# A change to a kernel

A Trainium2 kernel in Tile. Each change is traced through the code before it is run; then its result is given, and at the end why.

## The inputs

From the reference program:

~~~python
D_MODEL = 1024
BATCH = 1
SEQ = 1024
DEPTH = 2
HEAD_DIM = 64
BLOCK = 128
DIFF_HEADS = 6
DIFF_QK_DIM = HEAD_DIM // 2
DIFF_V_DIM = HEAD_DIM
DIFF_WIDTH = DIFF_HEADS * DIFF_V_DIM
GMLP_GROUPS = 4
GMLP_GROUP_DIM = 64
GMLP_WIDTH = GMLP_GROUPS * GMLP_GROUP_DIM
CHUNK = 128
SWA_HEADS = 6
SWA_KV_HEADS = 2
SWA_GROUP = SWA_HEADS // SWA_KV_HEADS
SWA_WIDTH = SWA_HEADS * HEAD_DIM
WINDOW = 128
MIX_WIDTH = DIFF_WIDTH + GMLP_WIDTH + SWA_WIDTH
IN_SIZES = (DIFF_HEADS * 2 * DIFF_QK_DIM, DIFF_HEADS * 2 * DIFF_QK_DIM, DIFF_WIDTH,
            GMLP_WIDTH, GMLP_WIDTH,
            SWA_WIDTH, SWA_KV_HEADS * HEAD_DIM, SWA_KV_HEADS * HEAD_DIM)
IN_WIDTH = 384 + 384 + 384 + 256 + 256 + 384 + 128 + 128
D_FF = ((-(-8 * D_MODEL // 3) + 255) // 256) * 256
PLE_DIM = 256
N_ATTN_HEADS = DIFF_HEADS + SWA_HEADS
ALIBI_MAX_EXP = 8.0
EPS = 1e-6
NEG_INF = -1e30
kernel_name = 'hybrid_parallel_group_encoder_block'
_drawn_inputs = setup_inputs
def setup_inputs(seed: int = 0) -> dict:
    key = jax.random.key(seed)
    ks = jax.random.split(key, 24)
    def nrm(k, shape, scale):
        return jax.random.normal(k, shape, jnp.float32) * scale
    def gain(k, shape):
        return 1.0 + 0.05 * jax.random.normal(k, shape, jnp.float32)
    L = DEPTH
    return {
        'x': nrm(ks[0], (BATCH, SEQ, D_MODEL), 1.0),
        'p': nrm(ks[1], (DEPTH, BATCH, SEQ, PLE_DIM), 1.0),
        'g_pre_mix': gain(ks[2], (L, D_MODEL)),
        'w_in': nrm(ks[3], (L, D_MODEL, IN_WIDTH), D_MODEL ** -0.5),
        'lam_q1': nrm(ks[4], (L, DIFF_QK_DIM), 0.1),
        'lam_k1': nrm(ks[5], (L, DIFF_QK_DIM), 0.1),
        'lam_q2': nrm(ks[6], (L, DIFF_QK_DIM), 0.1),
        'lam_k2': nrm(ks[7], (L, DIFF_QK_DIM), 0.1),
        'g_diff_sub': gain(ks[8], (L, DIFF_V_DIM)),
        'gmlp_ln_g': gain(ks[9], (L, GMLP_WIDTH)),
        'gmlp_ln_b': nrm(ks[10], (L, GMLP_WIDTH), 0.02),
        'w_spatial': nrm(ks[11], (L, GMLP_GROUPS, CHUNK, CHUNK), CHUNK ** -0.5),
        'b_spatial': gain(ks[12], (L, GMLP_GROUPS, CHUNK)),
        'swa_sinks': nrm(ks[13], (L, SWA_HEADS), 0.5),
        'w_out': nrm(ks[14], (L, MIX_WIDTH, D_MODEL), MIX_WIDTH ** -0.5),
        'g_post_mix': gain(ks[15], (L, D_MODEL)),
        'g_pre_ffn': gain(ks[16], (L, D_MODEL)),
        'w_ffn_in': nrm(ks[17], (L, D_MODEL, 2 * D_FF), D_MODEL ** -0.5),
        'w_ffn_out': nrm(ks[18], (L, D_FF, D_MODEL), D_FF ** -0.5),
        'g_post_ffn': gain(ks[19], (L, D_MODEL)),
        'w_ple_up': nrm(ks[20], (L, PLE_DIM, D_MODEL), PLE_DIM ** -0.5),
        'w_ple_gate': nrm(ks[21], (L, D_MODEL, D_MODEL), D_MODEL ** -0.5),
        'g_ple_gate': gain(ks[22], (L, D_MODEL)),
        'g_ple_post': gain(ks[23], (L, D_MODEL)),
    }
def setup_inputs(seed=0):
    import zlib
    import numpy as np
    out = dict(_drawn_inputs(seed))
    spreads = {}
    factors = {'lam_q2': 7.857, 'gmlp_ln_b': 5.204, 'swa_sinks': 5.932, 'g_ple_gate': 4.39}
    for name, (base, spread) in spreads.items():
        noise = np.random.default_rng([zlib.crc32(name.encode()), seed]).standard_normal(out[name].shape)
        drawn = base * np.exp(spread * noise) if base else spread * noise
        out[name] = __import__('jax').numpy.asarray(drawn.astype(out[name].dtype))
    for name, factor in factors.items():
        out[name] = (out[name] * factor).astype(out[name].dtype)
    return out
~~~

## The kernel

This version passes the check below. Parts that the changes do not touch are left out, as marked.

~~~python
import math
from contextlib import ExitStack
import numpy as np
import concourse.bass as bass
import concourse.tile as tile
from concourse import mybir
from concourse.masks import make_identity
from concourse._compat import with_exitstack
F32 = mybir.dt.float32
F32R = mybir.dt.float32r
F16 = mybir.dt.float16
BF16 = mybir.dt.bfloat16
# ... lines 13 to 15 left out
AX = mybir.AxisListType
P = 128
DM = 1024
S = 1024
NT = S // P
KT = DM // P
DEPTH = 2
HD = 64
DH = 6
SH = 6
GROUPS = 4
DFF = 2816
ND = DFF // P
PLE = 256
EPS = 1e-6
BIG = 1e32
HUGE = 3.0e38
C_AQ, C_AK, C_AV, C_BU, C_BV, C_CQ, C_CK, C_CV = 0, 384, 768, 1152, 1408, 1664, 2048, 2176
SLOPES = [float(np.exp2(np.float32(-8.0) * np.float32(k) / np.float32(12.0))) for k in range(1, 13)]
SWA_SLOPES, DIFF_SLOPES = SLOPES[:SH], SLOPES[SH:]
SCORE_BANKS = (0, 2)
PROJ_BANKS = (5, 6, 7)
AV_BANKS = (6, 7)
PT_BANKS = (4, 5)
FILL = "q03RrQ21"
FILL_FIRST = 5
STACK_AT = {11: (2,), 20: (3, 4, 5)}
WIDE_P = set(range(2, 28, 3)) | set(range(28, 38))
# ... lines 44 to 50 stand in the diff
    tc: tile.TileContext,
    x, p, g_pre_mix, w_in, lam_q1, lam_k1, lam_q2, lam_k2, g_diff_sub,
    gmlp_ln_g, gmlp_ln_b, w_spatial, b_spatial, swa_sinks, w_out, g_post_mix,
    g_pre_ffn, w_ffn_in, w_ffn_out, g_post_ffn, w_ple_up, w_ple_gate,
    g_ple_gate, g_ple_post, out,
):
    nc = tc.nc
    sb = ctx.enter_context(tc.tile_pool(name="sb", bufs=1))
    psp = ctx.enter_context(tc.tile_pool(name="ps", bufs=1, space=bass.MemoryType.PSUM))
    drp = ctx.enter_context(tc.tile_pool(name="dr", bufs=1, space=bass.MemoryType.DRAM))
    uid = [0]
    def nm(s):
        uid[0] += 1
        return f"{s}_{uid[0]}"
    def new(tag, shape, dt=F32):
        return sb.tile(shape, dt, tag=tag, name=nm(tag), bufs=BUFS[tag])
    def stat(k):
        if spos[0] + k > 256:
            spos[0] = 0
        spos[0] += k
        return stats[:, spos[0] - k : spos[0]]
    banks = psp.tile([P, 8, 512], F32, name="banks")
    stamp, held = list(range(8)), set()
    def pick(starts, width, hold):
        ok = [i for i in starts if not held & set(range(i, i + width))]
        i = min(ok, key=lambda j: max(stamp[j : j + width]))
        for j in range(i, i + width):
            stamp[j] = max(stamp) + 1
            if hold:
                held.add(j)
        return i
    def pbank2(hold=False):
        i = pick(SCORE_BANKS, 2, hold)
        return banks[:, i : i + 2]
    def pbank(among=range(4, 8), hold=False):
        i = pick(among, 1, hold)
        b = banks[:, i]
        bank_of[id(b)] = (i, b)
        return b
    bank_of = {}
    def pfree(b):
# ... lines 92 to 99 stand in the diff
    make_identity(nc, ident)
    neghalf = sb.tile([P, 8], F32, name="neghalf")
    nc.vector.memset(neghalf, -0.5)
    dist = sb.tile([P, 1920], F16, name="dist")
    wtab = sb.tile([P, 384], BF16, name="wtab")
    qscale = sb.tile([P, 8], F32, name="qscale")
    for j in range(3):
        for g in range(2):
            rows = slice(64 * g, 64 * g + 64)
            nc.vector.memset(qscale[rows, j : j + 1], -(32.0 ** -0.5) / DIFF_SLOPES[2 * j + g])
            nc.vector.memset(qscale[rows, 4 + j : 5 + j], -(64.0 ** -0.5) / SWA_SLOPES[j + 3 * g])
# ... lines 111 to 116 stand in the diff
    def split(hi, lo, src, eng):
        nc.scalar.activation(hi, src, AF.Copy)
        eng.tensor_tensor(lo, src, hi.bitcast(F32), op=ALU.subtract)
    def pair(tag):
        if tag in "WF":
# ... lines 122 to 139 stand in the diff
        r = stat(k)
        nc.gpsimd.tensor_tensor(r, v, neghalf[:, :k], op=ALU.pow)
        return r
    def norm(dst, src, junk, g):
        ss = stat(1)
# ... lines 145 to 182 stand in the diff
        for hf in range(2):
            pr = new(tags[hf], [P, 4, PLE])
            nc.sync.dma_start(pr, p[l, 0, hf * 512 : (hf + 1) * 512, :].rearrange("(t p) c -> p t c", p=P))
            for k in range(2):
                pp = pbank()
                for t in range(4):
                    nc.tensor.transpose(pp[:, t * P : (t + 1) * P], pr[:, t, k * P : (k + 1) * P], ident)
                hi = pT[k][0][:, hf * 512 : (hf + 1) * 512]
# ... lines 191 to 197 stand in the diff
        for hf in range(2):
            pe = pbank()
            for k in range(2):
                for a, b in ((0, 0), (0, 1), (1, 0)):
                    nc.tensor.matmul(pe, pT[k][a][:, t * P : (t + 1) * P], wup[k][b][:, hf * 512 : (hf + 1) * 512],
                                     start=(k == 0 and a == 0 and b == 0), stop=(k == 1 and a == 1))
            nc.scalar.activation(ev[:, hf], pe, AF.Copy)
        nc.sync.dma_start(e_d[l][t], ev)
    def load_wb(l, k):
        win = w_in[l]
        rows = slice(k * P, (k + 1) * P)
        return unit("W" if k < 6 else "F", lambda r: [
# ... lines 210 to 222 stand in the diff
        ti = new("P", [P, 1024], I32)
        nc.gpsimd.iota(ti[:, :960], pattern=[[-1, 960]], base=896 - 960 * c, channel_multiplier=1)
        nc.scalar.activation(dist[:, 960 * c : 960 * c + 960], ti[:, :960], AF.Abs)
    tw = new("P", [P, 1024])
    nc.vector.tensor_copy(tw[:, :384], dist[:, 768:1152])
    nc.gpsimd.affine_select(out=tw[:, :384], in_=tw[:, :384], pattern=[[-1, 384]], compare_op=ALU.is_ge,
                            fill=BIG, base=256, channel_multiplier=1)
    nc.gpsimd.affine_select(out=tw[:, :384], in_=tw[:, :384], pattern=[[1, 384]], compare_op=ALU.is_ge,
                            fill=BIG, base=0, channel_multiplier=-1)
    nc.vector.tensor_copy(wtab, tw[:, :384])
    for l in range(DEPTH):
        lam_init = 0.8 - 0.6 * math.exp(-0.3 * l)
        win = w_in[l]
        lay = sb.tile([P, 288], F32, tag="lay", name=nm("lay"), bufs=BUFS["lay"])
        gsub = lay[:, 0:64]
        sinks, nsink = lay[:, 64:70], lay[:, 72:78]
        bsp = lay[:, 80:84]
        nlam = lay[:, 84:85]
        lams = lay[:, 96:224].rearrange("p (a b) -> p a b", b=32)
        nc.sync.dma_start(gsub, g_diff_sub[l : l + 1, :].to_broadcast([P, 64]))
        nc.sync.dma_start(sinks, swa_sinks[l : l + 1, :].to_broadcast([P, 6]))
        nc.sync.dma_start(bsp, b_spatial[l].rearrange("g t -> t g"))
        for i, a in enumerate((lam_q1, lam_q2, lam_k1, lam_k2)):
            nc.sync.dma_start(lams[:, i], a[l : l + 1, :].to_broadcast([P, 32]))
        nc.vector.tensor_scalar(gsub, gsub, 1.0 - lam_init, None, op0=ALU.mult)
        nc.vector.tensor_scalar(nsink, sinks, -1.0, None, op0=ALU.mult)
        lp, le = lay[:, 224:288].rearrange("p (a b) -> p a b", b=32), lay[:, 88:90]
        nc.vector.tensor_tensor(lp, lams[:, 0:2], lams[:, 2:4], op=ALU.mult)
        nc.vector.tensor_reduce(le, lp, axis=AX.X, op=ALU.add)
        nc.scalar.activation(le, le, AF.Exp)
        nc.vector.tensor_tensor(nlam, le[:, 1:2], le[:, 0:1], op=ALU.subtract)
        nc.vector.tensor_scalar(nlam, nlam, -lam_init, None, op0=ALU.add)
        mixp = new("P", [P, 1024])
        wsT, lng, lnb = mixp[:, 0:512], mixp[:, 512:768], mixp[:, 768:1024]
        wsr = new("raw", [P, 1024])
        nc.sync.dma_start(wsr[:, :512].rearrange("t (g s) -> t g s", s=P), w_spatial[l].rearrange("g t s -> t g s"))
        nc.sync.dma_start(lng, gmlp_ln_g[l : l + 1, :].to_broadcast([P, 256]))
        nc.sync.dma_start(lnb, gmlp_ln_b[l : l + 1, :].to_broadcast([P, 256]))
        pw = pbank()
        for g in range(GROUPS):
            nc.tensor.transpose(pw[:, g * P : (g + 1) * P], wsr[:, g * P : (g + 1) * P], ident)
        nc.scalar.activation(wsT, pw, AF.Copy)
# ... lines 265 to 288 stand in the diff
                ps = pbank(PROJ_BANKS)
                cols_mm(ps, w, hf)
                st = new("G", [P, 2, 512], F32R)
                hi, lo = st[:, 0], st[:, 1]
                if qk == 0:
                    sc = qscale[:, j : j + 1]
                    nc.scalar.activation(hi, ps, AF.Copy, scale=sc)
                    nc.vector.scalar_tensor_tensor(lo, ps, sc, hi.bitcast(F32), op0=ALU.mult, op1=ALU.subtract)
                else:
                    nc.scalar.activation(hi, ps, AF.Copy)
                    nc.vector.tensor_tensor(lo, ps, hi.bitcast(F32), op=ALU.subtract)
# ... lines 300 to 306 stand in the diff
                def pieces(r):
                    rv = r.rearrange("p (k c) -> p k c", c=P)
                    return [(rv[:, :, 64 * g : 64 * g + 64],
                             win[:, C_CQ + 64 * (b + 3 * g) : C_CQ + 64 * (b + 3 * g) + 64]
                             .rearrange("(k p) c -> p k c", p=P)) for g in range(2)]
                w = unit("F", pieces, nc.vector)
            else:
                w = cols_unit("F", win, C_CK)
            for hf in range(2):
# ... lines 316 to 322 stand in the diff
                    if hf == 0:
                        ck.append(new("W", [P, 2, S])[:, 0])
                    nc.scalar.activation(ck[0][:, hf * 512 : (hf + 1) * 512], ps, AF.Copy)
                yield
        def swa(t, b):
            k0, k1 = max(0, t - 1), min(NT, t + 2)
            nk = k1 - k0
            off = (k0 - t + 1) * P
            n = nk * P
            nmx, ssum = stat(2), stat(2)
            pr = new("G", [P, 2, 512])
            sc2 = pbank2()
            for g in range(2):
                h = b + 3 * g
                sc = sc2[:, g]
                rows = slice(64 * g, 64 * g + 64)
                nc.tensor.matmul(sc[:, :n], c_view(t, b)[rows], ck[0][rows, k0 * P : k1 * P],
                                 start=True, stop=True)
            for g in range(2):
                h = b + 3 * g
                sc = sc2[:, g]
                pg = pr[:, g, :n]
                nc.vector.tensor_tensor_reduce(pg, sc[:, :n], wtab[:, off : off + n], SWA_SLOPES[h],
                                               nsink[:, h : h + 1], ALU.add, ALU.min, nmx[:, g : g + 1])
                nc.scalar.activation(pg, pg, AF.Exp, bias=nmx[:, g : g + 1], scale=-1.0, accum_out=ssum[:, g : g + 1])
            es = stat(2)
            nc.vector.tensor_tensor(es, nmx, sinks[:, b : b + 4 : 3], op=ALU.add)
            nc.scalar.activation(es, es, AF.Exp)
            yield
            po = pbank(AV_BANKS, hold=True)
            for g in range(2):
                pt = pbank(PT_BANKS)
                for j in range(nk):
                    nc.tensor.transpose(pt[:, j * P : (j + 1) * P], pr[:, g, j * P : (j + 1) * P], ident)
                pT_ = new("PT", [P, 512])
                nc.scalar.activation(pT_[:, :n], pt[:, :n], AF.Copy)
                for j in range(nk):
                    nc.tensor.matmul(po[64 * g : 64 * g + 64, 0:P],
                                     vt(k0 + j, 384 + 64 * g, 64), pT_[:, j * P : (j + 1) * P],
                                     start=(j == 0), stop=(j == nk - 1))
            nc.vector.tensor_tensor(ssum, ssum, es, op=ALU.add)
            rd = stat(2)
            nc.vector.reciprocal(rd, ssum)
            oT = new("O", [P, P])
            nc.scalar.activation(oT, po[:, 0:P], AF.Copy)
            pb = po[:, 256:384]
            nc.tensor.transpose(pb, oT, ident)
            nc.vector.tensor_tensor(c_view(t, b).rearrange("p (g d) -> p g d", g=2), pb.rearrange("p (g d) -> p g d", g=2),
# ... lines 371 to 379 stand in the diff
                for i2 in range(2):
                    src = bass.AP(base.tensor, base.offset + (0 if qk == 0 else S * i2),
                                  [[S if qk == 0 else 0, 2], [2 * S, 32], [1, S]])
                    nc.sync.dma_start(dst[64 * i2 : 64 * i2 + 64, qk].bitcast(F32), src)
            return dst
        def diff(h, t, slots, i):
            nmx, s = stat(2), stat(2)
            if i not in WIDE_P:
                pr = [new("P", [P, 1024]) for _ in range(2)]
            else:
                pw = new("W", [P, 2, 1024])
                pr = [pw[:, 0], pw[:, 1]]
            for c in range(2):
                sc = pbank2()
                for hf in range(2):
                    nc.tensor.matmul(sc[:, hf], slots[c][:, 0, t * P : (t + 1) * P],
                                     slots[c][:, 1, hf * 512 : (hf + 1) * 512], start=True, stop=True)
                pc = pr[c]
                nc.vector.tensor_tensor_reduce(pc, sc.rearrange("p a b -> p (a b)"),
                                               dist[:, 896 - 128 * t : 1920 - 128 * t], DIFF_SLOPES[h], HUGE,
                                               ALU.add, ALU.min, nmx[:, c : c + 1])
                nc.scalar.activation(pc, pc, AF.Exp, bias=nmx[:, c : c + 1], scale=-1.0, accum_out=s[:, c : c + 1])
            yield
            r = stat(2)
            nc.vector.reciprocal(r, s)
            cc = stat(1)
            nc.vector.tensor_scalar(cc, r[:, 1:2], s[:, 0:1], nlam, op0=ALU.mult, op1=ALU.mult)
            if i % 2:
                nc.gpsimd.tensor_scalar(pr[1], pr[1], cc, 1.0, op0=ALU.mult, op1=ALU.mult)
                nc.gpsimd.tensor_tensor(pr[0], pr[0], pr[1], op=ALU.add)
            else:
                nc.vector.scalar_tensor_tensor(pr[0], pr[1], cc, pr[0], op0=ALU.mult, op1=ALU.add)
            po = pbank(AV_BANKS, hold=True)
            for hf in range(2):
                pt = pbank(PT_BANKS)
                for j in range(4):
                    c0 = (hf * 4 + j) * P
                    nc.tensor.transpose(pt[:, j * P : (j + 1) * P], pr[0][:, c0 : c0 + P], ident)
                pT_ = new("PT", [P, 512])
                nc.scalar.activation(pT_, pt, AF.Copy)
                for j in range(4):
                    kt = hf * 4 + j
                    col = slice(64 * (kt % 2), 64 * (kt % 2) + 64)
                    nc.tensor.matmul(po[col, 0:P], vt(kt, 64 * h, 64), pT_[:, j * P : (j + 1) * P],
                                     start=(kt < 2), stop=(kt >= NT - 2))
            oT = new("O", [P, P])
# ... lines 426 to 432 stand in the diff
                nc.vector.tensor_scalar(y, pb[:, 0:64], r[:, 0:1], None, op0=ALU.mult)
            nc.vector.scalar_tensor_tensor(y, pb[:, 64:128], r[:, 0:1], y, op0=ALU.mult, op1=ALU.add)
# ... lines 435 to 441 stand in the diff
            ss = stat(6)
            nc.vector.tensor_reduce(ss, sv, axis=AX.X, op=ALU.add)
# ... lines 444 to 451 stand in the diff
                if k < 5:
                    wo.append(rows_unit("F" if k < 2 else "W", w_out[l], k, nc.gpsimd))
                else:
                    wo.append(unit("W", lambda r: [(r[64 * g : 64 * g + 64],
                                                       w_out[l, 640 + 64 * (k - 5) + 192 * g :
                                                             704 + 64 * (k - 5) + 192 * g, :]) for g in range(2)], nc.gpsimd))
        def mix_out(t):
# ... lines 459 to 475 stand in the diff
            for g in gens:
# ... lines 477 to 487 stand in the diff
        slots = {h: [stack(h, 0), stack(h, 1)] for h in range(2)}
        fill = chain([(proj_c(int(c)) if c in "0123" else proj_qk(1 + "qrQR".index(c) // 2, "qrQR".index(c) % 2, "F"))
                      for c in FILL])
        for _ in range(FILL_FIRST):
            next(fill)
        seq = [(h, t) for h in (0, 1, 2, 3) for t in range(NT)]
        seq += [(h, t) for t in range(NT) for h in (4, 5)]
        pend, spend = [], []
        ns, nf = 0, FILL_FIRST
        for i in range(len(seq) + 2):
            if i < len(seq):
                h, t = seq[i]
                for hh in STACK_AT.get(i, ()):
                    slots[hh] = [stack(hh, 0), stack(hh, 1)]
                if i == GAINS_AT:
                    gpm = gain("G", g_post_mix, l)
                    gpf = gain("G", g_pre_ffn, l)
                g = diff(h, t, slots[h], i)
                next(g)
                pend.append((g, h, t))
                if i >= WO_AT:
                    load_wo(1)
                while nf < min(16, FILL_FIRST + 0.558 * (i + 1)):
                    next(fill)
                    nf += 1
                while ns < min(24, 0.629 * (i - 5)):
                    sg = swa(ns % 8, [int(f) for f in FILL if f in "012"][ns // 8])
                    next(sg)
                    spend.append(sg)
                    ns += 1
            while len(spend) > (1 if ns < 24 else 0):
                next(spend.pop(0))
            while pend and (len(pend) > 1 or i >= len(seq) + (len(pend) < 2)):
                g, h, t = pend.pop(0)
                next(g)
                if h == 5 and t >= MIX_LAG:
                    next(mix_step, None)
                if i >= len(seq):
                    break
# ... lines 527 to 575 stand in the diff
            ss = stat(2)
# ... lines 577 to 583 stand in the diff
                nc.scalar.activation(junk, junk, AF.Square, accum_out=ss[:, hf : hf + 1])
                nc.vector.tensor_tensor(y[:, cols], sg, eg[:, cols], op=ALU.mult)
            sm = stat(1)
            nc.vector.tensor_tensor(sm, ss[:, 0:1], ss[:, 1:2], op=ALU.add)
# ... lines 588 to 605 stand in the diff
                yield
                yield
# ... lines 608 to 627 stand in the diff
def skew(fn, n, leads):
    gens = [fn(i) for i in range(n)]
    for s in range(-max(leads), n - min(leads)):
        for d in leads:
            if 0 <= s + d < n:
                next(gens[s + d])
        yield
def rstd_var(nc, stat, neghalf, var):
    v = stat(1)
    nc.vector.tensor_scalar(v, var, EPS, None, op0=ALU.add)
    r = stat(1)
    nc.gpsimd.tensor_tensor(r, v, neghalf[:, :1], op=ALU.pow)
    return r
_INS = ["x", "p", "g_pre_mix", "w_in", "lam_q1", "lam_k1", "lam_q2", "lam_k2", "g_diff_sub",
        "gmlp_ln_g", "gmlp_ln_b", "w_spatial", "b_spatial", "swa_sinks", "w_out", "g_post_mix",
        "g_pre_ffn", "w_ffn_in", "w_ffn_out", "g_post_ffn", "w_ple_up", "w_ple_gate",
        "g_ple_gate", "g_ple_post"]
_OUTS = [((1, 1024, 1024), "float32")]
def kernel(**inputs):
    import numpy as _np
    import concourse.bacc as _bacc
    import concourse.tile as _tile
    from concourse import mybir as _mybir
    from concourse.bass_utils import run_bass_kernel_spmd as _run
    nc = _bacc.Bacc("TRN2", target_bir_lowering=False, num_devices=1, dynamic_dma_scratch_size=1024)
    arrays, args = {}, []
    for name in _INS:
        a = _np.ascontiguousarray(inputs[name])
        arrays[f"in_{name}_dram"] = a
        args.append(nc.dram_tensor(f"in_{name}_dram", a.shape, _mybir.dt.from_np(a.dtype), kind="ExternalInput").ap())
    for i, (shape, dtype) in enumerate(_OUTS):
        dt = _mybir.dt.from_np(_np.dtype(dtype))
        args.append(nc.dram_tensor(f"out_{i}_dram", shape, dt, kind="ExternalOutput").ap())
# ... lines 661 to 665 left out
~~~

## The check

Each version is built for the chip and then run in the instruction-level simulator with its race detector on. The run must end, and the outputs must be finite and agree with the reference within bounds. A version can fail by a data race, a semaphore race, a deadlock, NaN or inf, wrong values, a read of memory that it has not written, or a refusal by the build. The simulator fills memory that was never written with NaN and refuses most reads of bytes that still belong to an earlier tile. Tile gives a tile its slot at its first write; tiles of one tag take their slots in the order in which the code first writes them, while other ready work may be reordered; a deadlock over slots is found when the kernel is built.

## Change 1, to the kernel above

~~~diff
--- before.py
+++ after.py
@@ -44,7 +44,7 @@
 MIX_LAG = 3
 GAINS_AT = 44
 WO_AT = 37
-BUFS = {"W": 6, "F": 2, "raw": 2, "V": 4, "P": 4, "PT": 3, "G": 2, "O": 3, "lay": 1}
+BUFS = {"W": 6, "F": 2, "raw": 2, "A": 7, "P": 4, "PT": 3, "G": 2, "O": 3, "lay": 1}
 @with_exitstack
 def encoder_kernel(
     ctx: ExitStack,
@@ -92,8 +92,17 @@
         i = bank_of[id(b)][0]
         held.discard(i)
         stamp[i] = max(stamp) + 1
-    X = sb.tile([P, NT, 2, DM], F32R, name="X")
-    T = sb.tile([P, NT, DM], F32, name="T")
+    def region(dt=F32):
+        return new("A", [P, 4, 1024], dt)
+    def rows_regions():
+        a = [region(), region()]
+        def row(t):
+            return a[t // 4][:, t % 4]
+        row.a = a
+        return row
+    def x_regions():
+        x = [[region(F32R) for _ in range(2)] for _ in range(2)]
+        return x, lambda t: (x[t // 4][0][:, t % 4], x[t // 4][1][:, t % 4])
     stats = sb.tile([P, 256], F32, name="stats")
     spos = [0]
     ident = sb.tile([P, P], F32, name="ident")
@@ -111,6 +120,7 @@
     x1_d = [[drp.tile([P, DM], F32, name=f"x1_{l}_{t}") for t in range(NT)] for l in range(DEPTH)]
     x3_d = [[drp.tile([P, DM], F32, name=f"x3_{l}_{t}") for t in range(NT)] for l in range(DEPTH - 1)]
     e_d = [[drp.tile([P, DM], F32, name=f"e_{l}_{t}") for t in range(NT)] for l in range(DEPTH)]
+    f_d = [[drp.tile([P, 2, 512], F32, name=f"f_{l}_{d}") for d in range(ND)] for l in range(DEPTH)]
     pre_d = [[drp.tile([P, 2, S], F32, name=f"pre_{l}_{b}") for b in range(6)] for l in range(DEPTH)]
     def x_src(l, t):
         return x[0, t * P : (t + 1) * P, :] if l == 0 else x3_d[l - 1][t]
@@ -122,18 +132,18 @@
             w = new(tag, [P, 2, 1024], F32R)
             return w[:, 0], w[:, 1]
         return new(tag, [P, 1024], F32R), new(tag, [P, 1024], F32R)
-    def unit(tag, pieces, eng=nc.vector, r=None):
+    def unit(tag, pieces, eng=nc.vector, r=None, w=None):
         r = new("raw", [P, 1024]) if r is None else r
         for view, src in pieces(r):
             nc.sync.dma_start(view, src)
-        w = pair(tag)
+        w = pair(tag) if w is None else w
         split(w[0], w[1], r, eng)
         return w
     def cols_unit(tag, w, c0, eng=nc.vector):
         return unit(tag, lambda r: [(r.rearrange("p (k c) -> p k c", c=P),
                                      w[:, c0 : c0 + P].rearrange("(k p) c -> p k c", p=P))], eng)
-    def rows_unit(tag, w, k, eng=nc.vector, r=None):
-        return unit(tag, lambda r: [(r, w[k * P : (k + 1) * P, :])], eng, r)
+    def rows_unit(tag, w, k, eng=nc.vector, r=None, to=None):
+        return unit(tag, lambda r: [(r, w[k * P : (k + 1) * P, :])], eng, r, to)
     def rstd(ss, k, n):
         v = stat(k)
         nc.vector.tensor_scalar(v, ss, 1.0 / n, EPS, op0=ALU.mult, op1=ALU.add)
@@ -145,38 +155,41 @@
         nc.scalar.activation(junk, src, AF.Square, accum_out=ss)
         r = rstd(ss, 1, DM)
         nc.vector.scalar_tensor_tensor(dst, src, r, g, op0=ALU.mult, op1=ALU.mult)
-    def to_X(src, t):
+    def transposes(src, hf):
+        pt = pbank()
+        for j in range(4):
+            c = (hf * 4 + j) * P
+            nc.tensor.transpose(pt[:, j * P : (j + 1) * P], src[:, c : c + P], ident)
+        return pt
+    def to_X(src, dst):
         for hf in range(2):
-            pt = pbank()
-            for j in range(4):
-                c = (hf * 4 + j) * P
-                nc.tensor.transpose(pt[:, j * P : (j + 1) * P], src[:, c : c + P], ident)
-            hi = X[:, t, 0, hf * 512 : (hf + 1) * 512]
+            pt = transposes(src, hf)
+            hi = dst[0][:, hf * 512 : (hf + 1) * 512]
             nc.scalar.activation(hi, pt, AF.Copy)
-            nc.vector.tensor_tensor(X[:, t, 1, hf * 512 : (hf + 1) * 512], pt, hi.bitcast(F32), op=ALU.subtract)
-    def gain(tag, g, l):
-        t = new(tag, [P, DM])
+            nc.vector.tensor_tensor(dst[1][:, hf * 512 : (hf + 1) * 512], pt, hi.bitcast(F32), op=ALU.subtract)
+    def gain(tag, g, l, t=None):
+        t = new(tag, [P, DM]) if t is None else t
         nc.sync.dma_start(t, g[l : l + 1, :].to_broadcast([P, DM]))
         return t
-    def rows_step(ps, t, units, k, halves=(0, 1)):
+    def rows_step(ps, x, units, k, halves=(0, 1)):
         for a, b in ((0, 0), (0, 1), (1, 0)):
             for hf in halves:
-                nc.tensor.matmul(ps[:, hf], X[:, t, a, k * P : (k + 1) * P], units[k][b][:, hf * 512 : (hf + 1) * 512],
+                nc.tensor.matmul(ps[:, hf], x[a][:, k * P : (k + 1) * P], units[k][b][:, hf * 512 : (hf + 1) * 512],
                                  start=(k == 0 and a == 0 and b == 0), stop=(k == len(units) - 1 and a == 1))
-    def rows_mm(units):
+    def rows_mm(units, x):
         done = {}
         def get(t):
             if t not in done:
                 done[t] = pbank2()
                 for k in range(len(units)):
-                    rows_step(done[t], t, units, k)
+                    rows_step(done[t], x(t), units, k)
             return done[t]
         return get
     def cols_mm(po, w, half):
         for k in range(KT):
             for a, b in ((0, 0), (0, 1), (1, 0)):
                 nc.tensor.matmul(po, w[a][:, k * P : (k + 1) * P],
-                                 X[:, 4 * half : 4 * half + 4, b, k * P : (k + 1) * P],
+                                 X[half][b][:, :, k * P : (k + 1) * P],
                                  start=(k == 0 and a == 0 and b == 0), stop=(k == KT - 1 and a == 1))
     def ple_prep(l, tags):
         pT = [pair("P") for _ in range(2)]
@@ -191,7 +204,9 @@
                 nc.scalar.activation(hi, pp, AF.Copy)
                 nc.vector.tensor_tensor(pT[k][1][:, hf * 512 : (hf + 1) * 512], pp, hi.bitcast(F32),
                                         op=ALU.subtract)
-        wup = [rows_unit("V", w_ple_up[l], k, r=T[:, 6 + k] if l == 0 else None) for k in range(2)]
+        wr = region(F32R)
+        wup = [rows_unit(None, w_ple_up[l], k, r=T(6 + k) if l == 0 else None, to=(wr[:, 2 * k], wr[:, 2 * k + 1]))
+               for k in range(2)]
         return wup, pT
     def ple_up(l, t, wup, pT, tag):
         ev = new(tag, [P, 2, 512])
@@ -210,13 +225,15 @@
             (r[:, 0:384], win[rows, C_AV : C_AV + 384]),
             (r[:, 384:512], win[rows, C_CV : C_CV + 128]),
             (r[:, 512:1024], win[rows, C_BU : C_BU + 512])])
+    T = rows_regions()
+    X, xt = x_regions()
     up = ple_prep(0, "FF")
     gm = gain("G", g_pre_mix, 0)
     wb = []
     for t in range(NT):
-        nc.sync.dma_start(T[:, t], x_src(0, t))
-        norm(T[:, t], T[:, t], new("PT", [P, DM], BF16), gm)
-        to_X(T[:, t], t)
+        nc.sync.dma_start(T(t), x_src(0, t))
+        norm(T(t), T(t), new("PT", [P, DM], BF16), gm)
+        to_X(T(t), xt(t))
         ple_up(0, t, *up, "G")
         wb.append(load_wb(0, t))
     for c in range(2):
@@ -265,24 +282,23 @@
         wb = wb if l == 0 else []
         while len(wb) < KT:
             wb.append(load_wb(l, len(wb)))
-        bmm = rows_mm(wb)
-        V = []
+        bmm = rows_mm(wb, xt)
+        V = region()
+        def vt(t, c0, n):
+            c0 += (t % 2) * 512
+            return V[:, t // 2, c0 : c0 + n]
         for t in range(NT):
-            if t % 2 == 0:
-                V.append(new("V", [P, 2, 512]))
             ps = bmm(t)
-            nc.scalar.activation(V[t // 2][:, t % 2], ps[:, 0], AF.Copy)
-            nc.scalar.activation(T[:, t, 384:640], ps[:, 1, 0:256], AF.Copy)
+            nc.scalar.activation(vt(t, 0, 512), ps[:, 0], AF.Copy)
+            nc.scalar.activation(T(t)[:, 384:640], ps[:, 1, 0:256], AF.Copy)
             bs, mv = stat(6), stat(2)
             nc.vector.bn_stats(bs, ps[:, 1, 256:512])
             nc.vector.bn_aggr(mv, bs)
             r = rstd_var(nc, stat, neghalf, mv[:, 1:2])
-            vn = T[:, t, 640:896]
+            vn = T(t)[:, 640:896]
             nc.vector.tensor_scalar(vn, ps[:, 1, 256:512], mv[:, 0:1], r, op0=ALU.subtract, op1=ALU.mult)
             nc.vector.tensor_tensor(vn, vn, lng, op=ALU.mult)
             nc.vector.tensor_tensor(vn, vn, lnb, op=ALU.add)
-        def vt(t, c0, n):
-            return V[t // 2][:, t % 2, c0 : c0 + n]
         def proj_qk(j, qk, tag):
             w = cols_unit(tag, win, (C_AQ, C_AK)[qk] + j * P)
             for hf in range(2):
@@ -300,7 +316,7 @@
                 nc.sync.dma_start(pre_d[l][2 * j + qk][:, :, hf * 512 : (hf + 1) * 512], st.bitcast(F32))
                 yield
         def c_view(t, b):
-            return T[:, t, 640 + P * b : 768 + P * b]
+            return T(t)[:, 640 + P * b : 768 + P * b]
         ck = []
         def proj_c(b):
             if b < 3:
@@ -316,7 +332,7 @@
                 ps = pbank(PROJ_BANKS)
                 cols_mm(ps, w, hf)
                 if b < 3:
-                    nc.scalar.activation(c_view(slice(4 * hf, 4 * hf + 4), b),
+                    nc.scalar.activation(T.a[hf][:, :, 640 + P * b : 768 + P * b],
                                          ps.rearrange("p (t c) -> p t c", c=P),
                                          AF.Copy, scale=qscale[:, 4 + b : 5 + b])
                 else:
@@ -371,9 +387,14 @@
                                     rd.unsqueeze(2).to_broadcast([P, 2, 64]), op=ALU.mult)
             pfree(po)
             yield
+        late = []
         def stack(h, c):
-            i = 2 * h + c - 4
-            dst = X[:, i] if h >= 4 else new("W", [P, 2, S], F32R)
+            if h >= 4:
+                if c == 0:
+                    late.append(region(F32R))
+                dst = late[-1][:, 2 * c : 2 * c + 2]
+            else:
+                dst = new("W", [P, 2, S], F32R)
             b0 = (h % 2) * 64 + c * 32
             for qk in range(2):
                 base = pre_d[l][2 * (h // 2) + qk][b0 : b0 + 32]
@@ -426,7 +447,7 @@
             (nc.scalar.copy if i > 40 else nc.vector.tensor_copy)(oT, po[:, 0:P])
             pb = po[:, 256:384]
             nc.tensor.transpose(pb, oT, ident)
-            y = T[:, t, 64 * h : 64 * h + 64]
+            y = T(t)[:, 64 * h : 64 * h + 64]
             if i < 32:
                 nc.scalar.activation(y, pb[:, 0:64], AF.Copy, scale=r[:, 0:1])
             else:
@@ -435,7 +456,7 @@
             pfree(po)
             yield
         def diff_norm(t):
-            ya = T[:, t, 0:384].rearrange("p (h d) -> p h d", d=64)
+            ya = T(t)[:, 0:384].rearrange("p (h d) -> p h d", d=64)
             sq = new("PT", [P, 512])
             sv = sq[:, :384].rearrange("p (h d) -> p h d", d=64)
             nc.scalar.activation(sv, ya, AF.Square)
@@ -444,8 +465,40 @@
             r = rstd(ss, 6, 64)
             nc.vector.tensor_tensor(sv, ya, r.unsqueeze(2).to_broadcast([P, 6, 64]), op=ALU.mult)
             nc.vector.tensor_tensor(ya, sv, gsub.unsqueeze(1).to_broadcast([P, 6, 64]), op=ALU.mult)
-        wo = []
-        omm = rows_mm(wo)
+        wo, yT = [], []
+        omm = rows_mm(wo, lambda t: (yT[0][:, t % 2 * 2], yT[0][:, t % 2 * 2 + 1]))
+        HT1, HT2, B = [], [], {}
+        def low(out, v, hi):
+            nc.vector.tensor_tensor(out, v, hi.bitcast(F32), op=ALU.subtract)
+        def bview(i):
+            if i not in B:
+                B[i] = region(F32R).rearrange("p (a h) c -> p a (h c)", a=2)
+            return [B[i][:, a].rearrange("p (k s c) -> p s k c", k=4, c=P) for a in range(2)]
+        def quarter(r, h):
+            return r[:, h * 512 : (h + 1) * 512].rearrange("p (k c) -> p k c", c=P)
+        def operand(i, s, x, y=None, op=None, eng=nc.vector):
+            hi, lo = [v[:, s] for v in bview(i)]
+            v = x
+            if y is not None:
+                v = new("PT", [P, 512]).rearrange("p (k c) -> p k c", c=P)
+                eng.tensor_tensor(v, x, y, op=op)
+            nc.scalar.activation(hi, v, AF.Copy)
+            low(lo, v, hi)
+        def first_operands(s):
+            b11, b21 = quarter(HT1[0][:, s], 0), quarter(HT1[0][:, s], 1)
+            operand(2, s, b11)
+            operand(4, s, b21, b11, ALU.subtract, nc.gpsimd)
+        def slice_operands(s):
+            b11, b22 = quarter(HT1[0][:, s], 0), quarter(HT2[s], 1)
+            operand(5, s, b22)
+            operand(1, s, b11, b22, ALU.add, nc.vector if s == 3 else nc.gpsimd)
+        def last_operands():
+            for i, h, src, op in ((3, 0, None, ALU.subtract), (6, 0, HT1, ALU.add), (7, 1, HT1, ALU.add)):
+                for s in range(4):
+                    if i == 3:
+                        operand(3, s, quarter(HT2[s], 0), quarter(HT2[s], 1), op)
+                    else:
+                        operand(i, s, quarter(HT1[0][:, s], h), quarter(HT2[s], h), op, (nc.vector, nc.gpsimd)[s % 2])
         def load_wo(n):
             for _ in range(min(n, KT - len(wo))):
                 k = len(wo)
@@ -459,17 +512,30 @@
             load_wo(KT)
             diff_norm(t)
             yield
-            to_X(T[:, t], t)
+            if t == 0:
+                yT.append(region(F32R))
+            to_X(T(t), (yT[0][:, t % 2 * 2], yT[0][:, t % 2 * 2 + 1]))
             yield
             ps = omm(t)
-            norm(T[:, t], ps.rearrange("p a b -> p (a b)"), T[:, t], gpm)
-            xr = new("P", [P, DM])
+            norm(T(t), ps.rearrange("p a b -> p (a b)"), T(t), gpm)
+            xr = new("P" if t < 4 else "raw", [P, DM])
             nc.sync.dma_start(xr, x_src(l, t))
-            nc.gpsimd.tensor_tensor(T[:, t], T[:, t], xr, op=ALU.add)
-            nc.sync.dma_start(x1_d[l][t], T[:, t])
-            norm(T[:, t], T[:, t], xr, gpf)
-            yield
-            to_X(T[:, t], t)
+            nc.gpsimd.tensor_tensor(T(t), T(t), xr, op=ALU.add)
+            nc.sync.dma_start(x1_d[l][t], T(t))
+            norm(T(t), T(t), xr, gpf)
+            yield
+            if t == 0:
+                HT1.append(region())
+            if t >= 4:
+                HT2.append(new("P", [P, DM]))
+            h = HT1[0][:, t] if t < 4 else HT2[t - 4]
+            for hf in range(2):
+                nc.scalar.activation(h[:, hf * 512 : (hf + 1) * 512], transposes(T(t), hf), AF.Copy)
+            if t >= 4:
+                first_operands(t - 4)
+                slice_operands(t - 4)
+            if t == 7:
+                last_operands()
             yield
         mix_step = skew(mix_out, NT, (2, 1, 0, -1))
         def chain(gens):
@@ -477,11 +543,12 @@
                 yield from g
         def gmlp():
             for g in range(GROUPS):
-                pm = pbank()
-                pv = pm.rearrange("p (t c) -> p t c", c=64)
-                nc.tensor.matmul(pv, wsT[:, g * P : (g + 1) * P], T[:, :, 640 + 64 * g : 704 + 64 * g], start=True, stop=True)
-                ub = T[:, :, 384 + 64 * g : 448 + 64 * g]
-                nc.vector.scalar_tensor_tensor(ub, pv, bsp[:, g : g + 1], ub, op0=ALU.add, op1=ALU.mult)
+                for hf in range(2):
+                    pv = pbank()[:, 0:256].rearrange("p (t c) -> p t c", c=64)
+                    nc.tensor.matmul(pv, wsT[:, g * P : (g + 1) * P], T.a[hf][:, :, 640 + 64 * g : 704 + 64 * g],
+                                     start=True, stop=True)
+                    ub = T.a[hf][:, :, 384 + 64 * g : 448 + 64 * g]
+                    nc.vector.scalar_tensor_tensor(ub, pv, bsp[:, g : g + 1], ub, op0=ALU.add, op1=ALU.mult)
             yield
         for _ in chain((proj_qk(0, 0, "W"), proj_qk(0, 1, "W"), gmlp())):
             pass
@@ -527,49 +594,98 @@
         for _ in mix_step:
             pass
         wfi, wfo = w_ffn_in[l], w_ffn_out[l]
+        def ffn_weights(d):
+            R = new("F", [P, 2, 2, 512])
+            for j in range(2):
+                nc.sync.dma_start(R[:, j].rearrange("p h (k c) -> p (h k) c", c=P),
+                                  wfi[:, j * DFF + d * P : j * DFF + (d + 1) * P].rearrange("(k p) c -> p k c", p=P))
+            Sa, Sd, S1 = new("G", [P, 2, 512]), new("G", [P, 2, 512]), new("PT", [P, 512])
+            H4, L4, M4 = [new("W", [P, 4, 512], F32R) for _ in range(3)]
+            M2 = new("raw", [P, 2, 512], F32R)
+            nc.gpsimd.tensor_tensor(Sa, R[:, :, 0], R[:, :, 1], op=ALU.add)
+            nc.scalar.activation(H4[:, 0:2], Sa, AF.Copy)
+            nc.scalar.activation(M4[:, 3], R[:, 1, 1], AF.Copy)
+            nc.scalar.activation(M4[:, 2], R[:, 0, 0], AF.Copy)
+            nc.gpsimd.tensor_tensor(S1, R[:, 0, 0], R[:, 1, 1], op=ALU.add)
+            nc.gpsimd.tensor_tensor(Sd, R[:, 0], R[:, 1], op=ALU.subtract)
+            nc.scalar.activation(M4[:, 1], S1, AF.Copy)
+            nc.scalar.activation(H4[:, 2:4], Sd, AF.Copy)
+            low(L4[:, 0:2], Sa, H4[:, 0:2])
+            low(M2[:, 1], R[:, 1, 1], M4[:, 3])
+            low(M2[:, 0], R[:, 0, 0], M4[:, 2])
+            low(M4[:, 0], S1, M4[:, 1])
+            low(L4[:, 2:4], Sd, H4[:, 2:4])
+            return {1: (M4[:, 1], M4[:, 0]), 2: (H4[:, 1], L4[:, 1]), 3: (M4[:, 2], M2[:, 0]), 4: (M4[:, 3], M2[:, 1]),
+                    5: (H4[:, 0], L4[:, 0]), 6: (H4[:, 2], L4[:, 2]), 7: (H4[:, 3], L4[:, 3])}
+        def product(bank, w, i, first=True):
+            for k in range(4):
+                for a, b in ((0, 0), (0, 1), (1, 0)):
+                    nc.tensor.matmul(bank, w[i][a][:, k * P : (k + 1) * P], B[i][:, b, k * 512 : (k + 1) * 512],
+                                     start=first and k == 0 and a + b == 0, stop=k == 3 and a == 1)
+        def ffn_in(d):
+            w = ffn_weights(d)
+            pa, pb = new("P", [P, 2, 512]), new("P", [P, 2, 512])
+            bank = {i: pbank(range(8), hold=True) for i in (2, 4)}
+            product(bank[2], w, 2)
+            nc.scalar.activation(pb[:, 0], bank[2], AF.Copy)
+            product(bank[4], w, 4)
+            nc.vector.tensor_tensor(pb[:, 0], bank[4], pb[:, 0], op=ALU.add)
+            for i, to in ((1, pa[:, 0]), (3, pa[:, 1])):
+                bank[i] = pbank(range(8), hold=True)
+                product(bank[i], w, i)
+                nc.scalar.activation(to, bank[i], AF.Copy)
+                pfree(bank[i])
+            nc.gpsimd.tensor_tensor(pb[:, 1], pa[:, 0], pa[:, 1], op=ALU.add)
+            bank[5] = pbank(range(8), hold=True)
+            product(bank[5], w, 5)
+            nc.vector.tensor_tensor(pa[:, 0], pa[:, 0], bank[5], op=ALU.subtract)
+            nc.vector.tensor_tensor(pa[:, 1], bank[5], pa[:, 1], op=ALU.add)
+            pfree(bank[5])
+            nc.scalar.activation(pa[:, 1], pa[:, 1], AF.Silu)
+            product(bank[2], w, 6, False)
+            nc.vector.tensor_tensor(pb[:, 1], pb[:, 1], bank[2], op=ALU.subtract)
+            pfree(bank[2])
+            nc.vector.tensor_tensor(pa[:, 1], pa[:, 1], pb[:, 1], op=ALU.mult)
+            product(bank[4], w, 7, False)
+            nc.vector.tensor_tensor(pa[:, 0], bank[4], pa[:, 0], op=ALU.add)
+            pfree(bank[4])
+            nc.scalar.activation(pa[:, 0], pa[:, 0], AF.Silu)
+            nc.vector.tensor_tensor(pa[:, 0], pa[:, 0], pb[:, 0], op=ALU.mult)
+            nc.sync.dma_start(f_d[l][d], pa)
+        for d in range(ND):
+            ffn_in(d)
+        T = rows_regions()
         for c in range(ND // 2):
             if l > 0:
                 if c == 1:
                     up = ple_prep(l, "GG")
                 if 2 <= c < 2 + NT:
                     ple_up(l, c - 2, *up, "G")
-            fs, ws = [], []
-            for d in (2 * c, 2 * c + 1):
-                wg = cols_unit("W", wfi, d * P)
-                wu = cols_unit("W", wfi, DFF + d * P)
-                f = new("F", [P, 2, S], F32R)
-                for hf in range(2):
-                    ps = pbank2()
-                    cols_mm(ps[:, 0], wg, hf)
-                    cols_mm(ps[:, 1], wu, hf)
-                    sg = new("PT", [P, 512])
-                    nc.scalar.activation(sg, ps[:, 0], AF.Silu)
-                    nc.vector.tensor_tensor(sg, sg, ps[:, 1], op=ALU.mult)
-                    hi = f[:, 0, hf * 512 : (hf + 1) * 512]
-                    nc.scalar.activation(hi, sg, AF.Copy)
-                    nc.vector.tensor_tensor(f[:, 1, hf * 512 : (hf + 1) * 512], sg, hi.bitcast(F32), op=ALU.subtract)
-                fs.append(f)
-                ws.append(rows_unit("W", wfo, d))
+            ds = (2 * c, 2 * c + 1)
+            fs = [unit("FW"[c % 2], lambda r: [(r, f_d[l][d].rearrange("p a c -> p (a c)"))]) for d in ds]
+            ws = [rows_unit("W", wfo, d) for d in ds]
             for t in range(NT):
                 for hf in range(2):
-                    po = pbank()
+                    po = pbank(range(8))
                     for i in range(2):
                         for a, b in ((0, 0), (0, 1), (1, 0)):
-                            nc.tensor.matmul(po, fs[i][:, a, t * P : (t + 1) * P], ws[i][b][:, hf * 512 : (hf + 1) * 512],
+                            nc.tensor.matmul(po, fs[i][a][:, t * P : (t + 1) * P], ws[i][b][:, hf * 512 : (hf + 1) * 512],
                                              start=(i == 0 and a == 0 and b == 0), stop=(i == 1 and a == 1))
-                    acc = T[:, t, hf * 512 : (hf + 1) * 512]
+                    acc = T(t)[:, hf * 512 : (hf + 1) * 512]
                     if c == 0:
                         nc.scalar.activation(acc, po, AF.Copy)
                     else:
                         nc.vector.tensor_tensor(acc, po, acc, op=ALU.add)
+        X, xt = x_regions()
+        gv = region()
         gpo = gain("G", g_post_ffn, l)
         gpg = gain("G", g_ple_gate, l)
-        gpp = gain("V", g_ple_post, l)
-        gnx = gain("V", g_pre_mix, l + 1) if l + 1 < DEPTH else None
+        gpp = gain(None, g_ple_post, l, gv[:, 0])
+        gnx = gain(None, g_pre_mix, l + 1, gv[:, 1]) if l + 1 < DEPTH else None
         wg = [rows_unit("W" if k < 6 else "F", w_ple_gate[l], k, nc.gpsimd) for k in range(KT)]
-        gmm = rows_mm(wg)
+        gmm = rows_mm(wg, xt)
         def ple_tail(t):
-            e, eg, y = new("V", [P, DM]), new("G", [P, DM]), new("P", [P, DM])
+            e, eg, y = gv[:, 1], new("G", [P, DM]), new("P", [P, DM])
             nc.sync.dma_start(e, e_d[l][t])
             nc.gpsimd.tensor_tensor(eg, e, gpp, op=ALU.mult)
             ps = pbank2()
@@ -577,7 +693,7 @@
             for hf in range(2):
                 cols = slice(hf * 512, (hf + 1) * 512)
                 for k in range(KT):
-                    rows_step(ps, t, wg, k, (hf,))
+                    rows_step(ps, xt(t), wg, k, (hf,))
                 sg, junk = new("PT", [P, 512]), new("PT", [P, 512])
                 nc.scalar.activation(sg, ps[:, hf], AF.Sigmoid)
                 nc.vector.tensor_tensor(junk, sg, e[:, cols], op=ALU.mult)
@@ -588,18 +704,18 @@
             r = rstd(sm, 1, DM)
             for hf in range(2):
                 cols = slice(hf * 512, (hf + 1) * 512)
-                nc.vector.scalar_tensor_tensor(y[:, cols], y[:, cols], r, T[:, t, cols], op0=ALU.mult, op1=ALU.add)
+                nc.vector.scalar_tensor_tensor(y[:, cols], y[:, cols], r, T(t)[:, cols], op0=ALU.mult, op1=ALU.add)
                 nc.sync.dma_start(out[0, t * P : (t + 1) * P, cols], y[:, cols])
         def ple(t):
             junk = new("PT", [P, DM], BF16)
-            norm(T[:, t], T[:, t], junk, gpo)
-            xr = new("V", [P, DM])
+            norm(T(t), T(t), junk, gpo)
+            xr = gv[:, 2]
             nc.sync.dma_start(xr, x1_d[l][t])
-            nc.gpsimd.tensor_tensor(T[:, t], T[:, t], xr, op=ALU.add)
+            nc.gpsimd.tensor_tensor(T(t), T(t), xr, op=ALU.add)
             h1 = new("P", [P, DM])
-            norm(h1, T[:, t], h1, gpg)
-            yield
-            to_X(h1, t)
+            norm(h1, T(t), h1, gpg)
+            yield
+            to_X(h1, xt(t))
             yield
             if l + 1 == DEPTH and t + 1 == NT:
                 ple_tail(t)
@@ -608,20 +724,20 @@
             ps = gmm(t)
             sg = new("P", [P, DM])
             nc.scalar.activation(sg, ps.rearrange("p a b -> p (a b)"), AF.Sigmoid)
-            er = new("V", [P, DM])
+            er = gv[:, 3]
             nc.sync.dma_start(er, e_d[l][t])
             nc.vector.tensor_tensor(sg, sg, er, op=ALU.mult)
             norm(sg, sg, er, gpp)
-            nc.vector.tensor_tensor(T[:, t], T[:, t], sg, op=ALU.add)
+            nc.vector.tensor_tensor(T(t), T(t), sg, op=ALU.add)
             if l + 1 < DEPTH:
-                nc.sync.dma_start(x3_d[l][t], T[:, t])
+                nc.sync.dma_start(x3_d[l][t], T(t))
                 h2 = new("P", [P, DM])
-                norm(h2, T[:, t], h2, gnx)
+                norm(h2, T(t), h2, gnx)
             else:
-                nc.sync.dma_start(out[0, t * P : (t + 1) * P, :], T[:, t])
+                nc.sync.dma_start(out[0, t * P : (t + 1) * P, :], T(t))
             yield
             if l + 1 < DEPTH:
-                to_X(h2, t)
+                to_X(h2, xt(t))
             yield
         for _ in skew(ple, NT, (2, 1, 0, -1)):
             pass
~~~

### Trace

1. Hunks in order.
- `BUFS`: `"V": 4` goes, `"A": 7` comes. `X` and `T` become `region()` tiles [P,4,1024], 16 KiB each, tag "A".
- New DRAM tiles `f_d`. `unit`, `rows_unit` and `gain` take a given destination. `to_X`, `rows_step`, `rows_mm` and `cols_mm` take views instead of `X[:, t]`.
- `ple_prep` puts `wup` in a region. The start creates `T` (2 regions) and `X` (4).
- `V` is one region. `proj_c` and `gmlp` work by halves. `late` stacks for h = 4, 5 are regions.
- `mix_out`: `yT` region, `HT1` region, `HT2` in "P", operands `B[i]` in regions, with temporaries in "PT".
- The FFN is rewritten as seven products over `B[1..7]`, with weights in F, G, PT, W and raw, and results through `f_d`. Then come new `T`, new `X` and `gv`.

2. Space. Old: X 64 KiB, T 32 KiB, V 4 x 4 KiB, together 112 KiB. New: 7 x 16 = 112 KiB. The new shapes under the other tags are: W [P,4,512] 8 KiB, F [P,2,2,512] 8 KiB, raw [P,2,512] 4 KiB, P and G 4 KiB, PT 2 KiB. Each equals the size its tag already had, so the total is unchanged.

3. Start, layer 0. T 2, X 4 and `wr` 1 make seven slots. `T(6 + k)` serves as raw staging for `wup`, then `dma_start(T(t), x_src(0, t))` overwrites it at t = 6, 7. That is a tracked write after read. `wr` ends with the last `ple_up(0, 7, ...)`, and the next region is `V`, which can take that slot. No emitted work that `wr` needs comes after V's first write.

4. Does `late` at i = 20 wait for X for ever? X is read by the `fill` generators. `nf < min(16, 5 + 0.558*(i+1))` gives 5 + 11.16 = 16.16 at i = 19, so the 16th step is emitted there. STACK_AT[20] then asks for h = 4 and 5, two regions, after every X reader. `rows_mm(wb, xt)` has finished too. Live: T 2, V, late 2 = five.

5. The split views. `T.a[hf][:, :, 640 + P*b : ...]` covers four rows of 128 columns, matching `ps` as 4 x 128. `gmlp` uses 4 x 64 = 256 columns per half, matching `pbank()[:, 0:256]`. `vt` adds `(t % 2) * 512` in row t // 2 and stays inside 1024. `X[half][b][:, :, k*P...]` gives a 512-column moving operand. The shapes agree.

6. Mix steps. `skew(mix_out, NT, (2, 1, 0, -1))` runs s = -2..8. Stage 1 of t = 0 (s = -1) takes `yT`; stage 3 of t = 0 (s = 1) takes `HT1`. Live: T 2, V, late 2, yT, HT1 = seven. At s = 5, stage 3 of t = 4 calls `first_operands(0)` and `slice_operands(0)`: B[2], B[4], B[5], B[1] in that order. Emission of diff has ended by then, so V and both late regions can be released for B[2], B[4] and B[5].

7. Does B[1] stall fatally? It needs the slot of `yT`, whose last readers are the matmuls of `omm(7)` at s = 7, emitted later. Those need `to_X(T(7))`, `wo` and score banks. They use no PT tile, since `norm` there takes T(t) or xr as junk. `diff_norm(7)` with its PT tile is at the head of s = 5, before B[1]. The blocked `operand(1, 0, ...)` holds one PT tile, yet nothing on the path to `omm(7)` needs its result. Other ready work may pass it. That wait can end.

8. `last_operands()` at s = 8, t = 7. Live regions then: T.a 2, HT1, B[2], B[4], B[5], B[1] = seven. The last read of T is `transposes(T(t), hf)` for t = 7, just before, so both T regions free. B[3] takes one (its sources are HT2 only), B[6] the other. Live: HT1 plus six B = seven.

9. B[7] is the eighth. Which region can free for it? B[1..6] are read by `product(...)` in every `ffn_in(d)`, d = 0..21. Each `ffn_in` also reads B[7] (`product(bank[4], w, 7, False)`) and the six stay live until d = 21, which follows d = 0's use of B[7] through the held banks and the tag order. The only candidate is HT1.

10. When does HT1 free? Its readers include `operand(7, s, quarter(HT1[0][:, s], 1), quarter(HT2[s], 1), ADD)` for s = 0..3. Each does `v = new("PT", ...)`, `eng.tensor_tensor(v, x, y, op=op)` (reads HT1), `nc.scalar.activation(hi, v, AF.Copy)` (writes B[7]), then `low(lo, v, hi)`.
- s = 0: v0 takes a PT slot, HT1 row 0 is read. The write of hi is B[7]'s first write and waits for HT1's release.
- s = 1: v1 takes a second slot. Its hi goes to the same B[7], unallocated.
- s = 2: v2 takes the third slot.
- s = 3: v3 needs a fourth slot, but `"PT": 3`. v0 is released only after `low` for s = 0, which reads B[7].

11. Could the temporaries be fewer? For i = 7, `y` is given, so every slice takes a fresh PT tile; `bview(7)` hands out all slices in one region. The B[6] temporaries drain, since B[6] has T's slot, so they neither help nor harm. The circle is: first write of B[7] -> release of HT1 -> v3's `tensor_tensor` -> PT slot -> release of v0 -> `low` on B[7]. Reordering breaks no edge of it: PT tiles are first written in code order, so v3 cannot precede v0, and HT1's release depends on all its accessors.

12. Is the count of regions right? The keys are 2, 4, 5, 1, 3, 6, 7, seven distinct B tiles. HT1 is `region()`, not a "P" tile; only HT2 is in P. Eight live against seven slots, so the cycle stands.

13. Remaining places. `ffn_weights`: the `low` calls read only tiles written above them; w[1] is M4[:,1] and M4[:,0], both written. On the chip `product(..., first=False)` adds on held banks 2 and 4 whose bits are still set, since no other `start` reaches a held bank. `f_d` is written by `dma_start(f_d[l][d], pa)` before `unit` reads it. After the FFN, T 2, X 4 and gv 1 make seven; for l = 1 `wr` sits beside T only. `gv[:, 1]` is shared by gnx and the tail's `e`, but the tail exists only at l + 1 == DEPTH, where gnx is None.

14. Weighing. No shape or operand refusal was found before the schedule is made. The circle at B[7] holds on every schedule, already in layer 0. The forecast is a slot deadlock between tags "A" and "PT", which would be found when the kernel is built.

Verdict before the run: it deadlocks (chance of passing: 5 in 100).

### Result

The version deadlocked.

~~~text
DeadlockException: Deadlock detected!
Tile F_501_5382 (needed by I-5383, InstDMACopy from kernel.py::600) is waiting for a slot of tag 'F' of pool 'sb' (bufs=2); all of that tag's slots are held by F_481_5136, F_491_5259.
Tile A_476_5119 (needed by I-5122, InstActivation from kernel.py::485) is waiting for a slot of tag 'A' of pool 'sb' (bufs=7); all of that tag's slots are held by A_431_4433, A_449_4868, A_450_4871, A_452_4876, A_453_4879, A_466_5085, A_471_5102.
Tile PT_480_5132 (needed by I-5133, InstTensorTensor from kernel.py::484) is waiting for a slot of tag 'PT' of pool 'sb' (bufs=3); all of that tag's slots are held by PT_477_5120, PT_478_5124, PT_479_5128.
If the tiles on a line above must be live at the same time, raise bufs= for their tag or give some of them another tag.
  line 777, in kernel: with _tile.TileContext(nc, schedule_with_timeline_sim=True) as tc:
~~~

## Why change 1 failed

Another version passed the same check. Against the failing version (the hunks that bear on the fault; one other is left out):

~~~diff
--- before.py
+++ after.py
@@ -492,13 +492,13 @@
             b11, b22 = quarter(HT1[0][:, s], 0), quarter(HT2[s], 1)
             operand(5, s, b22)
             operand(1, s, b11, b22, ALU.add, nc.vector if s == 3 else nc.gpsimd)
+        def sums(s):
+            operand(3, s, quarter(HT2[s], 0), quarter(HT2[s], 1), ALU.subtract)
+            (nc.vector if s == 3 else nc.gpsimd).tensor_tensor(HT2[s], HT1[0][:, s], HT2[s], op=ALU.add)
         def last_operands():
-            for i, h, src, op in ((3, 0, None, ALU.subtract), (6, 0, HT1, ALU.add), (7, 1, HT1, ALU.add)):
+            for i in (6, 7):
                 for s in range(4):
-                    if i == 3:
-                        operand(3, s, quarter(HT2[s], 0), quarter(HT2[s], 1), op)
-                    else:
-                        operand(i, s, quarter(HT1[0][:, s], h), quarter(HT2[s], h), op, (nc.vector, nc.gpsimd)[s % 2])
+                    operand(i, s, quarter(HT2[s], i - 6))
         def load_wo(n):
             for _ in range(min(n, KT - len(wo))):
                 k = len(wo)
@@ -528,6 +528,9 @@
                 HT1.append(region())
             if t >= 4:
                 HT2.append(new("P", [P, DM]))
+            if t == 7:
+                for s in range(3):
+                    sums(s)
             h = HT1[0][:, t] if t < 4 else HT2[t - 4]
             for hf in range(2):
                 nc.scalar.activation(h[:, hf * 512 : (hf + 1) * 512], transposes(T(t), hf), AF.Copy)
@@ -535,6 +538,7 @@
                 first_operands(t - 4)
                 slice_operands(t - 4)
             if t == 7:
+                sums(3)
                 last_operands()
             yield
         mix_step = skew(mix_out, NT, (2, 1, 0, -1))
~~~

Eight "A" regions are needed at once against `"A": 7`, and `"PT": 3` closes the circle. `A_476_5119` is B[7]. By the order of the names, its holders are HT1 (`A_431_4433`) and B[2], B[4], B[5], B[1], B[3], B[6]. Those six are still to be read by the products of `ffn_in`, so only HT1 can make room.

In `last_operands()` with i = 7, every slice takes a PT tile, adds HT1 and HT2 into it, and then writes and reads B[7]. Slices 0 to 2 hold `PT_477_5120`, `PT_478_5124` and `PT_479_5128` until their `low`. Slice 3's add (`I-5133`) also reads HT1 but waits for `PT_480_5132`. So HT1 is not released, and `I-5122`, the first write into B[7], waits for it. The `F_501_5382` line, the third `ffn_weights`, is a consequence.

The deciding rule comes from the message and the stated slot rule: a slot is given at first write and returned after all accessors.

In the repair, `sums(s)` adds HT1 into HT2 in place. `operand(i, s, quarter(HT2[s], i - 6))` then needs neither HT1 nor PT. HT1's last read is in `sums(3)`, before B[6] and B[7] are written, so seven slots suffice. This cures the circle.

On a chip. The build stops while the instructions are being ordered, so no program exists and nothing reaches a chip.

The trace in hindsight. The forecast was right. Steps 9 to 11 decided it: B[7] as the eighth region, HT1 as the only one to free, and slice 3 short of a PT slot. The message's holders match one by one.

Steps 4, 7 and 8 hold false words.
- Step 4, "at i = 19, so the 16th step is emitted there": at i = 17 the bound is 5 + 0.558*18 = 15.044, so `nf` reaches 16 there.
- Step 7, "It needs the slot of `yT`": T.a[0] is last read by the transposes of T(3) at s = 4, so V, two late regions and T.a[0] give four slots for B[2], B[4], B[5], B[1].
- Step 8, "Live regions then: T.a 2": only T.a[1] is left. B[3] can take yT's slot and B[6] that of T.a[1].

The total of eight is unaffected.

To carry over. When a change moves operands into one rotating tag, count the tiles live at the last first write, and check whether the tile that must free has readers whose temporaries drain only through the tile waiting for its slot. Here four slices with three PT slots closed that circle.
